# A change to a kernel

A Trainium2 kernel in raw Bass. Each change is traced through the code before it is run; then its result is given, and at the end why.

## The inputs

From the reference program:

~~~python
D_MODEL = 1024
BATCH = 1
SEQ = 256
DEPTH = 1
HEAD_DIM = 64
RWKV_HEADS = 6
RWKV_W = RWKV_HEADS * HEAD_DIM
D_DECAY_LORA = 64
D_AAA_LORA = 64
D_GATE_LORA = 128
RWKV_SPLITS = (RWKV_W, RWKV_W, RWKV_W, D_DECAY_LORA, D_AAA_LORA, D_GATE_LORA)
RWKV_COLS = sum(RWKV_SPLITS)
GN_EPS = 64e-5
NSA_Q_HEADS = 6
NSA_KV_GROUPS = 2
NSA_Q_PER_KV = NSA_Q_HEADS // NSA_KV_GROUPS
NSA_W = NSA_Q_HEADS * HEAD_DIM
NSA_KV_W = NSA_KV_GROUPS * HEAD_DIM
NSA_N_BRANCH = 3
NSA_SPLITS = (NSA_W,) + (NSA_KV_W,) * 6 + (NSA_Q_HEADS * NSA_N_BRANCH,)
NSA_COLS = sum(NSA_SPLITS)
CMP_LEN = 32
CMP_STRIDE = 16
CMP_HIDDEN = 128
SEL_LEN = 64
SEL_TOPK = 16
WINDOW = 512
Q_BLOCK = 64
FORCED_BONUS = 1e3
NEG_INF = -1e30
S5_GROUPS = 16
S5_CH = 16
S5_W = S5_GROUPS * S5_CH
S5_STATE = 64
DT_MIN = 0.001
DT_MAX = 0.1
D_MIX = RWKV_W + NSA_W + S5_W
N_IN = RWKV_COLS + NSA_COLS + S5_W
D_FF = 2816
CONV_W = 3
PLE_DIM = 256
NORM_EPS = 1e-6
DEPTH_2 = 2
N_POOL_LAYERS = DEPTH_2 // 2
ATTN_BLOCK = 128
def setup_inputs(seed=0):
    out = dict(first_inputs(seed))
    for name, value in second_inputs(seed + 1).items():
        if name != "x":
            out[name + "_2"] = value
    return out
def setup_inputs(seed=0):
    import zlib
    import numpy as np
    out = dict(_drawn_inputs(seed))
    spreads = {}
    factors = {'post_mix_norm': 3.738,
     'pre_ffn_norm': 3.498,
     'post_ffn_norm': 4.765,
     'rw_k_k': 7.73,
     'rw_k_a': 4.228,
     'rw_gn_w': 4.828,
     'rw_gn_b': 4.522,
     'cmp_pe_k': 64.0,
     'cmp_pe_v': 8.0,
     's5_lam_re': 64.0,
     's5_lam_im': 25.6,
     's5_log_dt': 26.544,
     's5_b_re': 36.896,
     's5_b_im': 35.752,
     's5_c_re': 36.808,
     's5_c_im': 36.28,
     'conv_b': 3.578,
     'ple_norm': 8.0,
     'ada_b_2': 3.27,
     'norm1_g_2': 7.089,
     'norm2_g_2': 4.892,
     'pool_scale_2': 3.654,
     'kv_norm_g_2': 8.0,
     'kv_ada_b_2': 8.0,
     'ffn_conv_b_2': 8.0}
    for name, (base, spread) in spreads.items():
        noise = np.random.default_rng([zlib.crc32(name.encode()), seed]).standard_normal(out[name].shape)
        drawn = base * np.exp(spread * noise) if base else spread * noise
        out[name] = __import__('jax').numpy.asarray(drawn.astype(out[name].dtype))
    for name, factor in factors.items():
        out[name] = (out[name] * factor).astype(out[name].dtype)
    return out
~~~

## The kernel

This version passes the check below. Parts that the changes do not touch are left out, as marked.

~~~python
import itertools
import math
from contextlib import ExitStack
import concourse.bass as bass
from concourse import mybir
F32 = mybir.dt.float32
F32R = mybir.dt.float32r
ALU = mybir.AluOpType
ACT = mybir.ActivationFunctionType
AX = mybir.AxisListType
P = 128
T = 256
D = 1024
KT = D // P
FF = 2816
FT = FF // P
# ... lines 17 to 42 left out
class Ledger:
    def __init__(self, eng, own):
        self.eng, self.own, self.count, self.open = eng, own, {}, {}
    def emit(self, ins, signal=None, value=None):
        signal = signal or self.own
        ins.then_inc(signal, 1)
        self.count[signal.name] = value or self.count.get(signal.name, 0) + 1
        self.open[signal.name] = (signal, self.count[signal.name])
# ... lines 51 to 54 left out
def two_block_kernel(nc, a, out):
    ctx = ExitStack()
    with ctx:
        sems = {}
        def sem(name):
            if name not in sems:
                sems[name] = ctx.enter_context(nc.semaphore(name))
            return sems[name]
# ... lines 63 to 108 left out
        hn = place("hn", HN, F32, KT, T)
# ... lines 110 to 185 left out
        eb, sqb, yb = at(6656, KT, T), at(8704, KT, T), at(10752, KT, T)
# ... lines 187 to 195 left out
        hn2 = at(14400, KT, T)
# ... lines 197 to 249 left out
        def kmaj(w, c0, c1, k0=0, k1=KT):
            return w.rearrange("(k p) n -> p k n", p=P)[:, k0:k1, c0:c1]
        def k256(w, i, k0=0, k1=KT):
            return [kmaj(w, 256 * i, 256 * i + 256, k0, k1)]
# ... lines 254 to 287 left out
        for f in range(3):
# ... lines 289 to 292 left out
            for m in range(4):
                for i in range(3):
                    chunk_src["down", f, m, i] = k256(ffn_down[f], m, 8 * i, min(8 * i + 8, FT))
                    split.add(("down", f, m, i))
# ... lines 297 to 310 left out
                whole = shaped(flat, KT, 256 // n, n)
                return [whole[:, :, i, :] for i in range(256 // n)]
            return [shaped(flat, *chunk_src[key][0].shape[1:])]
        job_no = {}
        psum_ready = sem("psum_ready")
        bank_free = [sem(f"bank_free{b}") for b in range(BANKS)]
        bank_no = {}
# ... lines 318 to 323 stand in the diff
        def given_back(job):
            if job[0] in ("wd", "xs"):
                i = job[1]
                if i in (1, 3):
                    return (sem("h_ready"), KT) if i == 1 else (sem("x_split"), KT * 4)
                if i == 4:
                    return sem("eb_scaled"), KT
# ... lines 331 to 346 left out
        def freed(job):
            return given_back(job) or (bank_free[bank_no[job]], free_rank[job])
# ... lines 349 to 375 left out
        def _(pe):
# ... lines 377 to 379 left out
            ada_open, held = [False], set()
            last_in, ranks, turn_of = {}, [0] * BANKS, [0]
            ADA_BANK = BANKS - 1
            def numbered(job, bank):
                job_no[job] = len(job_no)
                bank_no[job], last_in[bank] = bank, job
                if not given_back(job):
                    ranks[bank] += 1
                    free_rank[job] = ranks[bank]
                current[0] = job
            def emptied(bank):
                if bank in last_in:
                    pe.wait_ge(*freed(last_in[bank]))
            def next_bank():
                while turn_of[0] in held or turn_of[0] == ADA_BANK and ada_open[0]:
                    turn_of[0] = (turn_of[0] + 1) % BANKS
                bank = turn_of[0]
                turn_of[0] = (bank + 1) % BANKS
                emptied(bank)
                return bank
            def opened(job):
                bank = next_bank()
                numbered(job, bank)
                return banks[:, bank, :]
            def held_back():
                bank = next_bank()
                held.add(bank)
                return bank
            begun = set()
            def in_turn(key):
                if key not in chunk_no:
                    slot = len(chunk_no) % SLOTS
                    chunk_no[key] = len(chunk_no)
                    landed_count[slot] += 16 * len(chunk_src[key])
                    chunk_landed[key] = (landed[slot], landed_count[slot])
                    if key in split:
                        split_no[key] = len(split_no)
            def chunk(key):
                if key not in begun:
# ... lines 419 to 422 left out
                    elif key in split:
# ... lines 424 to 433 left out
            def copied(job):
                pe.wait_ge(*freed(job))
            def mm(o, l, r, start=True, stop=True, **k):
                return nc.tensor.matmul(o, l, r, start=start, stop=stop, **k)
            def close(ins, jobs=1):
                ins.then_inc(psum_ready, jobs)
# ... lines 440 to 465 left out
                                        k == 0, k == KT - 1)
                close(last)
            def split_rows(job, outs, key, x):
                b = opened(job)
                w = chunk(key)
                for cols_, cut in outs:
                    for k in range(KT):
# ... lines 473 to 481 stand in the diff
                for n, k in enumerate(ks):
                    pe.wait_ge(sem("x_high"), KT * (rnd + 1) + n + 1)
                    for b, (w_lo, w_hi) in todo:
                        mm(b, w_hi[:, k, :], high[:, k, :], start=(n == 0), stop=False)
                        mm(b, w_lo[:, k, :], high[:, k, :], start=False, stop=False)
                for t, (b, (_, w_hi)) in enumerate(todo):
                    for n, k in enumerate(ks):
# ... lines 489 to 499 stand in the diff
                if ks[-1] == KT - 1:
                    close(last)
            def spread(i, scratch=True):
                for x in range(3 if scratch else 0):
                    opened(("xs", i, x))
                b = opened(("wd", i))
                pe.wait_ge(sem("rs_small"), NORM_ORDER.index(i) + 1)
                for s in range(2):
                    last = mm(b[:, s * P:s * P + P], rs_of(i)[:, 2 + s:3 + s].broadcast_to([P, P]), ident[:, :])
# ... lines 509 to 515 stand in the diff
                    split_tile(*tiles[7], x)
                    return
                last_tile(tiles[7][0], tiles[7][1], x, ms)
            def last_tile(job, key, x, ms):
                b = opened(job)
# ... lines 521 to 533 stand in the diff
                mean_square_of(i, opened(("ms", i)), sq, tuple(range(KT)))
            def ple(m):
                tile(("pl", m), ("ple", 0), 128 * m, pT, kts=2)
            ada_used = [0]
            def ada(n=1):
                for _ in range(n):
                    if ada_left:
                        i = ada_left[0]
# ... lines 542 to 548 left out
                        if final:
                            numbered(("adas", late_one), ADA_BANK)
# ... lines 551 to 568 left out
            def ada_columns(late_one=False):
                copied(("adas", late_one))
# ... lines 571 to 580 left out
            mean_square(0, hn)
# ... lines 582 to 587 left out
            first_tiles(-1, zt[:2], xz)
# ... lines 589 to 608 left out
            copied(("bT",))
            copied(("cT",))
            for i in range(2):
                copied(("u", i))
# ... lines 613 to 624 left out
            def compressed_hidden():
                b = opened(("cmq",))
                w1 = [chunk(("cmp", v))[0] for v in range(2)]
                for i in range(4):
                    copied(("kc", i))
# ... lines 630 to 645 left out
            def compressed_keys():
                copied(("cmph",))
# ... lines 648 to 653 left out
            def compressed_scores():
                copied(("kcT",))
                for i in range(3):
                    copied(("q", i))
# ... lines 658 to 682 left out
            def nsa_values(i):
                s, g = i // 6, (i % 6) // 3
                copied(("np", i))
# ... lines 686 to 691 left out
            def compressed_values():
# ... lines 693 to 695 left out
                copied(("vc",))
                for s in range(2):
                    copied(("ct", s))
# ... lines 699 to 711 left out
            for j in range(8):
# ... lines 713 to 716 left out
                elif j == 1:
                    copied(("cmq",))
                    turn(("cmph",), [chid])
                elif j == 2:
                    compressed_keys()
                elif j == 3:
                    compressed_scores()
                    for i in range(4):
                        copied(("kd", i))
                    nsa_scores(0)
                elif j >= 5:
# ... lines 728 to 733 left out
            for i in range(3, 12):
# ... lines 735 to 745 left out
                elif i == 7:
# ... lines 747 to 753 left out
                elif i == 8:
# ... lines 755 to 758 left out
                elif i == 10:
# ... lines 760 to 780 left out
            def inverse_step(name, lw, rw):
                for s in range(2):
                    if name == "Y1":
                        pe.wait_ge(sem("tri_ready"), s + 1)
                    for p in range(2):
                        if name in ("Ya", "Yb"):
                            pe.wait_ge(sem("tri_low"), 4)
                        for needed in INV_NEEDS[name]:
                            copied((needed, s, p))
                        b = opened((name, s, p))
                        for c in range(3):
                            o = b[:, c * P:c * P + P]
                            if rw is None:
# ... lines 794 to 797 left out
            def masked_values(s):
                for p in range(2):
                    copied(("MT", s, p))
                for x in range(4):
                    copied(("tk", s, x))
# ... lines 803 to 808 left out
            def solved(s):
                copied(("mv", s))
                for p in range(2):
                    copied(("T32", s, p))
# ... lines 813 to 816 left out
            def blocks(s):
                for p in range(2):
                    copied(("au", s, p))
# ... lines 820 to 832 left out
            def receptance(s):
                for p in range(2):
                    copied(("Rb", s, p))
# ... lines 836 to 841 left out
            def state(q):
                s, r = q // 4, q % 4
                copied(("E", s, r))
                copied(("H", 0, 0) if q == 1 else ("st", q - 1))
# ... lines 846 to 850 left out
            def outputs(s):
                for p in range(2):
                    copied(("Rk", s, p))
# ... lines 854 to 862 left out
                copied(("st", 3 if s == 0 else 6))
                copied(("rt", s))
# ... lines 865 to 875 left out
            for s in range(2):
                for p in range(2):
                    copied(("N", s, p))
            for name, lw, rw, _add, _dst in INV:
# ... lines 880 to 882 left out
                elif name == "Ya":
                    tokens_out(0, (2, 3))
                elif name == "Yb":
                    gram("MT", 0)
                elif name in ("T8", "T16"):
# ... lines 888 to 912 left out
            for s in range(2):
                copied(("ol", s))
# ... lines 915 to 929 left out
            for i in range(2):
                copied(("glu", i))
            for c in range(3):
                copied(("oT", c))
# ... lines 934 to 940 left out
            projection(0, "out", "out", (hn_lo, hn_hi), (1, sqb), (3, 4, 5, 6, 7, 0, 1, 2))
# ... lines 942 to 944 left out
            def ffn(f, first, ms):
                tiles = [((nm, f, 2 * i + x), (nm, f, i), 128 * x) for i in range(FT // 2) for nm in ("ug", "uu")
                         for x in range(2)]
                first_tiles(first, tiles[:4], (hn_lo, hn_hi))
                for t in tiles[4:]:
                    split_tile(*t, (hn_lo, hn_hi))
                for m in range(4):
                    if f == 0 and m == 2:
                        b = opened(("ms", 4))
                        pe.wait_ge(sem("eb_sum"), 1)
                        for s in range(2):
                            last = mm(b[:, s:s + 1], hn[:, 0, s * P:s * P + P], ones_mean[:, 0:1], start=(s == 0),
                                      skip_group_check=True)
# ... lines 958 to 971 stand in the diff
                        for i in range(2):
                            for k in range(n):
                                t = 8 * c + k
                                if m == 0 and i == 0:
                                    pe.wait_ge(sem("act_split"), FT * f + t + 1)
# ... lines 977 to 989 stand in the diff
                ple(m)
            mean_square(2, hn)
            ple(6)
            ple(7)
            spread(2)
            ffn(0, 1, (3, sqb))
            projection(2, "pg", "pleg", (hn_lo, hn_hi))
            mean_square(5, hn)
            spread(5)
            def grouped(gq):
                for i in range(2):
                    copied(("pi", 2 * gq + i))
# ... lines 1002 to 1008 left out
            def pooled(gq):
                for s in range(2):
                    copied(("pv", gq, s))
# ... lines 1012 to 1016 left out
            tiles = [(("pi", m), ("pin", m // 2), 128 * (m % 2)) for m in range(8)]
            first_tiles(3, tiles[:4], (hn_lo, hn_hi))
            split_tile(*tiles[4], (hn_lo, hn_hi))
            pe.wait_ge(sem("bands_ready"), 1)
            grouped(0)
            split_tile(*tiles[5], (hn_lo, hn_hi))
            grouped(1)
            pooled(0)
            split_tile(*tiles[6], (hn_lo, hn_hi))
            pooled(1)
            grouped(2)
            split_tile(*tiles[7], (hn_lo, hn_hi))
# ... lines 1029 to 1031 left out
            projection(4, "po", "pout", (eT_lo, eT_hi), (6, hn))
            ffn(1, 5, (7, hn))
# ... lines 1034 to 1058 left out
            def dil_scores(i):
                hp, s = i // 2, i % 2
                c, y, nk = hp // 2, hp % 2, P * (s + 1)
                if s == 0:
                    for br in range(3):
                        copied(("dk", c, br, y))
                        copied(("dq", c, br, y))
# ... lines 1066 to 1084 left out
            def dil_values(i):
                hp, s = i // 2, i % 2
                c = hp // 2
                for x in range(2):
                    for kt in range(s + 1):
                        copied(("dp", i, x, kt))
                if i % 4 == 0:
                    for br in range(3):
                        for x in range(2):
                            copied(("dv", c, br, x))
# ... lines 1095 to 1103 left out
            first_tiles(6, [(("dk", 0, br, i), ("kv", 4 * br), 128 * i) for br in range(2) for i in range(2)],
# ... lines 1105 to 1116 left out
            def out_passes(m, bank, ks):
                w = chunk(("do", m // 2))
                cut = slice(128 * (m % 2), 128 * (m % 2) + 128)
                for k in ks:
                    last = three_passes(banks[:, bank, 0:T], [v[:, k, cut] for v in w], (hn_lo[:, k, :], hn_hi[:, k, :]),
                                        k == 0, k == KT - 1)
                return last
            out_banks = []
            def out_begun(n):
                pe.wait_ge(sem("x_high"), KT * 9 + 6)
                pe.wait_ge(sem("x_split"), KT * 9 + 6)
                for _ in range(n):
                    out_banks.append(held_back())
                    out_passes(len(out_banks) - 1, out_banks[-1], range(6))
# ... lines 1131 to 1144 left out
                    for n in range(2):
                        in_turn(("do", n))
                    ada()
                if i == 14:
                    ada_columns(True)
                if i >= 14:
                    out_begun(2)
            dil_values(15)
# ... lines 1153 to 1162 stand in the diff
            for s in range(2):
                for f in range(2):
                    for k in range(4):
                        if s == 0:
                            pe.wait_ge(sem("hn_ready"), 4 * f + k + 1)
                    turn(("fin", 2 * s + f), [hn[:, 4 * f + k, s * P:s * P + P] for k in range(4)])
        def taker(eng):
            def take(job):
                eng.wait_ge(psum_ready, job_no[job] + 1)
                return bank_of(job)
            return take
        def norm_slots(i):
            if ("xs", i, 0) not in job_no:
                return []
            return [bank_of(("xs", i, x))[:, 0:T] for x in range(3)]
        second_slots = [bank_of(("xs", 7, x))[:, 0:T] for x in (1, 2)]
# ... lines 1179 to 1345 left out
        def _(dve):
            led = Ledger(dve, sem("dve_own"))
            v = nc.vector
            take0 = taker(dve)
            ada_jobs = [("adc", False), ("adc", True)]
            settle = led.settle
            def modulation_before(job):
                while ada_jobs and job_no[ada_jobs[0]] < job_no[job]:
                    aj = ada_jobs.pop(0)
                    i0, n = (LATE_ADA[0], len(LATE_ADA)) if aj[1] else (0, 28)
                    b = shaped(take0(aj)[:, 0:4 * n], 4, n)
# ... lines 1357 to 1367 left out
            def take(job):
                modulation_before(job)
                return take0(job)
# ... lines 1371 to 1373 left out
            def tt(o, x, y, op, signal=None, value=None):
                led.emit(v.tensor_tensor(o, x, y, op), signal, value)
            def ts(o, x, s1, op0, s2=None, op1=ALU.bypass, signal=None, value=None):
                led.emit(v.tensor_scalar(o, x, s1, s2, op0, op1) if s2 is not None else
# ... lines 1378 to 1384 left out
            MUL, ADD, SUB = ALU.mult, ALU.add, ALU.subtract
            def low_part(n, low, x, high):
                dve.wait_ge(sem("x_high"), KT + n + 1)
                tt(low, x, high.bitcast(F32), SUB, sem("x_split"))
            led.emit(v.memset(stage[:, :, :], 0.0), sem("stage_clear"))
            led.emit(v.memset(cond_pad[:, :, :], 0.0))
            led.emit(v.memset(eps_col, EPS), sem("stage_clear"))
# ... lines 1392 to 1397 stand in the diff
                return take(("wd", i))[:, 0:T], norm_slots(i)
            def scaled_parts(i, gain, rnd, high, low, signal, shift=None, slots=None):
                wide, x = slots or norm_scale(i)
                n = len(x)
                for step in range(KT + n - 1):
                    if step < KT:
                        k = step
                        if k >= n:
                            dve.wait_ge(sem("x_split"), KT * (rnd + 1) + k - n + 1)
                        stt(x[k % n], h[:, k, :], gain(k), wide, MUL, MUL, signal)
                    if step >= n - 1:
                        k = step - n + 1
                        y = x[k % n]
                        dve.wait_ge(sem("x_high"), KT * (rnd + 1) + k + 1)
                        if shift is None:
# ... lines 1413 to 1425 left out
            placed(("ms", 0))
# ... lines 1427 to 1578 left out
            for j in range(8):
# ... lines 1580 to 1602 left out
                elif j == 4:
# ... lines 1604 to 1616 left out
                elif j > 4:
# ... lines 1618 to 1626 left out
            for i in range(3, 12):
# ... lines 1628 to 1630 left out
                if i == 5:
# ... lines 1632 to 1635 left out
                    for m in range(2):
                        b = take(("glu", m))
                        tt(hn[:, 6 + m, :], b[:, 0:T], s5g[:, m, :], MUL, *freed(("glu", m)))
                elif i == 6:
# ... lines 1640 to 1653 left out
                elif i == 7:
# ... lines 1655 to 1662 left out
                elif i == 8:
# ... lines 1664 to 1668 left out
                elif i == 9:
# ... lines 1670 to 1684 left out
                elif i == 10:
# ... lines 1686 to 1711 left out
            for name, _l, _r, add, to in INV:
                for s in range(2):
                    for p in range(1 if add is None else 2):
                        b = take((name, s, p))
                        if add is None:
# ... lines 1717 to 1729 left out
            for k in range(3, 8):
                low_part(k - 3, hn_lo[:, k, :], hn[:, k, :], hn_hi[:, k, :])
# ... lines 1732 to 1791 left out
            def add_normed(i, gain, y):
                wide, x = norm_scale(i)
                scaled = []
                for k in range(KT + 1):
                    if k < KT:
# ... lines 1797 to 1799 left out
                        scaled.append(led.count["dve_own"])
                    if k:
                        own_done(scaled[k - 1])
                        tt(h[:, k - 1, :], h[:, k - 1, :], x[(k - 1) % 3], ADD, sem("h_ready"))
            def add_normed_split(i, gain, y, rnd, high, low):
                wide, x = norm_scale(i)
                scaled = []
                for k in range(KT + 2):
                    if k < KT:
                        if k >= 3:
                            dve.wait_ge(sem("x_split"), KT * (rnd + 1) + k - 2)
                        stt(x[k % 3], y[:, k, :], col(gain, k), wide, MUL, MUL)
                        scaled.append(led.count["dve_own"])
                    if 1 <= k <= KT:
                        own_done(scaled[k - 1])
# ... lines 1815 to 1818 left out
            def ffn(f):
                W0, B0, n = (row0["conv_w"], row0["conv_b"], 44) if f == 0 else \
                    (row0["fconv_w"] + 66 * (f - 1), row0["fconv_b"] + 22 * (f - 1), 22)
                def in_psum(j):
                    return bank_of(("ug", f, j))[:, T:2 * T] if f == 0 else bank_of(("uu", f, j))[:, 0:T]
# ... lines 1824 to 1836 left out
                def convolved(x, j, between=None):
# ... lines 1838 to 1843 left out
                    first_tap = led.count["dve_own"]
                    if between is not None:
                        act_low(between)
                    dve.wait_ge(sem("dve_own"), first_tap)
# ... lines 1848 to 1855 left out
                    if f == 0:
                        convolved(1, j + 1, j)
                    else:
                        act_low(j)
                    product(j + 1)
                act_low(FT - 1)
                if f:
# ... lines 1863 to 1870 stand in the diff
                                             (1, 1, cols("norm1", 8, 8)))):
                c0 = 48 * l + 8 * sc
                stt(gsc[:, 8 * n:8 * n + 8], mod[:, c0:c0 + 8], 1.0, gn, ADD, MUL, sem("gains"))
            ffn(0)
            dve.wait_ge(sem("eb_squares"), 4)
            for n in (4, 2, 1):
                tt(hn[:, 0:n, :], hn[:, 0:n, :], hn[:, n:2 * n, :], ADD, sem("eb_sum") if n == 1 else None)
# ... lines 1878 to 1883 left out
            settle()
            for br in (1, 2):
                m = bdist[:, br, :, :]
                ts(m, m.bitcast(mybir.dt.int32), 1.0, ALU.min, FAR, MUL)
            settle()
            for br in (1, 2):
                tt(bdist[:, br, :, :], bdist[:, br, :, :], dist[:, :, :], ALU.max)
# ... lines 1891 to 1896 stand in the diff
            gated = []
            for m in range(KT + 1):
                if m < KT:
                    dve.wait_ge(sem("pg_act"), m + 1)
                    g = bank_of(("pg", m))[:, 0:T]
                    stt(g, g, 1.0, eb[:, m, :], ADD, MUL)
                    gated.append((g, led.count["dve_own"]))
                if m:
                    g, n = gated[m - 1]
                    own_done(n)
# ... lines 1907 to 1911 left out
            def pooled(m):
                dve.wait_ge(sem("pp_scaled"), m + 1)
                low_part(32 + m, eT_lo[:, m, :], bank_of(("pp", m))[:, T:2 * T], eT_hi[:, m, :])
# ... lines 1915 to 1917 left out
                pooled(m)
            grouped(2)
            pooled(4)
            pooled(5)
            grouped(3)
            pooled(6)
            pooled(7)
# ... lines 1925 to 1930 stand in the diff
            settle()
            wide, _ = modulated(7, 2, 6, hn_lo, hn_hi, 96)
            dve.wait_ge(sem("x_split"), KT * 8)
            modulated(7, 3, 7, hn2_lo, hn2_hi, 48, slots=(wide, second_slots))
            slopes48 = dilated_slopes(48)
            def dil_bias(i):
                hp, s = i // 2, i % 2
# ... lines 1938 to 1979 left out
                    dil_inverse(i + 1)
                if i == 13:
                    for m in range(6):
                        low_part(64 + m, hn_lo[:, m, :], attn[:, m, :], hn_hi[:, m, :])
            dil_out(15)
            for m in (6, 7):
                low_part(64 + m, hn_lo[:, m, :], attn[:, m, :], hn_hi[:, m, :])
# ... lines 1987 to 1992 stand in the diff
            settle()
            wide, _ = norm_scale(9)
            for k in range(KT):
                stt(hn[:, k, :], h[:, k, :], col("final", k), wide, MUL, MUL, sem("hn_ready"))
            for s in range(2):
                b = take(("fin", 2 * s))
                copy(outt[:, s, 0:512], b, *freed(("fin", 2 * s)))
        @block.scalar
        def _(act_):
            led = Ledger(act_, sem("act_own"))
            take0 = taker(act_)
            sum_jobs = [("adas", False), ("adas", True)]
            settle = led.settle
            def af(o, x, func=ACT.Identity, signal=None, value=None, **k):
                led.emit(nc.scalar.activation(o, x, func, **k), signal, value)
            def sums_before(job):
                while sum_jobs and job_no[sum_jobs[0]] < job_no[job]:
                    aj = sum_jobs.pop(0)
                    af(late_sums if aj[1] else sums, take0(aj), ACT.Identity, *freed(aj))
# ... lines 2012 to 2014 left out
            def reach(job, limit=99):
                sums_before(job)
                while high_done[0] < len(split_order) and limit:
                    limit -= 1
                    n = high_done[0]
                    key = split_order[n]
                    before = [split_order[n - HI_SLOTS]] if n >= HI_SLOTS else []
                    earlier = before + chunk_order[max(0, chunk_no[key] - SLOTS):max(0, chunk_no[key] - SLOTS + 1)]
                    home_free = ("au", 1, 1) if n < 2 else ("ol", 1)
                    if any(used_at[x] >= job_no[job] for x in earlier) or job_no[job] <= job_no[home_free]:
                        break
                    if n in (0, 2):
                        act_.wait_ge(psum_ready, job_no[home_free] + 1)
                    if n < 2:
                        act_.wait_ge(*freed(("T32", 1, 0)))
                        act_.wait_ge(*freed(("T32", 1, 1)))
                    for x in before:
                        act_.wait_ge(*chunk_used[x])
                    act_.wait_ge(*chunk_landed[key])
                    raw, _, high = chunk_flat(key)
                    af(high, raw, ACT.Identity, sem("hi_ready"))
                    high_done[0] += 1
# ... lines 2037 to 2044 stand in the diff
            act_.wait_ge(sem("stage_clear"), 2)
            stage_rows(act_, soon[1::2], sem("soon_in"))
            def sqrt_table():
                settle()
                af(drv[:, 21:22], eps_col, ACT.Sqrt)
            def squares(dst_, after, between=()):
                sqrt_table()
                for k0, k1 in ((0, 2), (2, 4), (4, 6), (6, 7), (7, 8)):
                    if k0 // 2 < len(between):
                        ple(between[k0 // 2])
# ... lines 2055 to 2060 stand in the diff
            def high_parts(i, n, high, bias=lambda k: None, slots=None):
                x = slots or norm_slots(i)
                for k in range(KT):
                    act_.wait_ge(sem("x_scaled"), KT * n + k + 1)
                    high_part(high[:, k, :], x[k % len(x)], **({} if bias(k) is None else {"bias": bias(k)}))
            squares(hn, lambda k: act_.wait_ge(*freed(("xT", k // 2))))
            def early_high(c):
                if c >= 2:
# ... lines 2069 to 2109 left out
            jobs = [(rw, i) for i in range(11)] + [(q_, i) for i in range(3)]
            by_chunk = [jobs[2 * c:2 * c + 2] for c in range(7)] + [[(vtok_, 0), (vtok_, 1)]] + \
# ... lines 2112 to 2133 left out
            for s in range(2):
                reach(("cs", 1, 1))
                act_.wait_ge(sem("cmp_shifted"), s + 1)
                af(csc[:, s, :, 0:NCMP], csc[:, s, :, 0:NCMP], ACT.Exp, sem("cmp_exp"))
            def nsa_exp(i):
                s, u = i // 6, i % 2
                nk = P * (s + 1)
                reach(("ns", i))
# ... lines 2142 to 2153 left out
            for i in range(12):
# ... lines 2155 to 2157 left out
                if i == 3:
                    for f in range(2):
                        for j in range(4 * f, 4 * f + 4):
                            reach(("y5", j))
                            act_.wait_ge(*freed(("y5", j)))
                        af(ygel[:, f, :], ygel[:, f, :], ACT.Gelu_apprx_tanh, sem("ygel_ready"))
                elif i == 5:
# ... lines 2165 to 2167 left out
                elif i == 6:
# ... lines 2169 to 2171 left out
                elif i == 7:
# ... lines 2173 to 2178 left out
                    reach(("gp", 2))
# ... lines 2180 to 2183 left out
                elif i == 8:
                    reach(("kks", 2))
                    act_.wait_ge(sem("kk_rec"), 1)
                    af(W[5], W[5], ACT.Sqrt, sem("kk_root"))
            for c in range(3):
                b = take(("oT", c))
                high_part(hn_hi[:, 3 + c, :], b[:, 0:T])
                af(hn[:, 3 + c, :], b[:, 0:T], ACT.Identity, *freed(("oT", c)))
            for m in range(2):
                gone(("glu", m))
                high_part(hn_hi[:, 6 + m, :], hn[:, 6 + m, :])
# ... lines 2195 to 2204 left out
            for name, _l, _r, add, dst_ in INV:
                if add is None:
                    for s in range(2):
                        b = take((name, s, 1))
                        af(tmat(s, dst_)[:, 1], shaped(b[:, 0:384], 3, P), ACT.Identity, *freed((name, s, 1)))
# ... lines 2210 to 2221 left out
            reach(("rt", 1))
            outputs(1)
            def ple(m):
                b = take0(("pl", m))
                af(eb[:, m, :], b[:, 0:T], ACT.Identity, *freed(("pl", m)))
            for c in range(3):
                af(zs[:, 3 + c, :], take0(("gm", c))[:, 0:T], ACT.Square, sem("gn_sq"))
            for c in range(3):
                af(zs[:, c, :], bank_of(("gm", c))[:, 0:T], ACT.Identity, *freed(("gm", c)))
            sqrt_table()
            b = take0(("gv",))
            af(gn_small[:, 0].rearrange("p a b c -> p (a b c)"), b[:, 0:12], ACT.Sqrt, *freed(("gv",)), bias=gn_eps_col)
            ple(0)
            ple(1)
            reach(("gw", 2), 1)
# ... lines 2237 to 2247 stand in the diff
            def modulate(i, n, high, sh, slots=None):
                high_parts(i, n, high, lambda k: mod[:, sh + k:sh + k + 1], slots)
            def ffn(f):
                W0, B0, n = (row0["conv_w"], row0["conv_b"], 44) if f == 0 else \
                    (row0["fconv_w"] + 66 * (f - 1), row0["fconv_b"] + 22 * (f - 1), 22)
                def own(x, j):
                    b = take((("ug", "uu")[x], f, j))
                    if j >= 2:
# ... lines 2256 to 2259 left out
                def gated(j):
                    reach(("uu", f, j))
                    t = ct[:, j % 2, 0, :]
                    if f == 0:
                        act_.wait_ge(sem("conv_done"), j + 1)
                        af(bank_of(("ug", f, j))[:, T:2 * T], t, ACT.Gelu_apprx_tanh, sem("gate_act"))
                    else:
                        act_.wait_ge(*freed(("ug", f, j)))
                        af(t, t, ACT.Silu, sem("gate_act"))
                for j in range(0, FT, 2):
                    own(0, j)
                    own(0, j + 1)
                    gated(j)
                    if f == 0:
                        own(1, j)
# ... lines 2275 to 2281 stand in the diff
            root(2)
            ple(6)
            ple(7)
            high_parts(2, 1, hn_hi)
            ffn(0)
# ... lines 2287 to 2295 stand in the diff
                act_.wait_ge(sem("h_ready"), 8 + k + 1)
                high_part(hn_hi[:, k, :], x[k % 3])
                af(h[:, k, :], x[k % 3], ACT.Identity, sem("h_copied"))
            for m in range(8):
                b = take(("pg", m))
                af(b[:, 0:T], b[:, 0:T], ACT.Tanh, sem("pg_act"), scale=0.5)
            squares(hn, h_at(2))
# ... lines 2303 to 2321 left out
            pool_in(6)
            for m in (2, 3):
                pooled(m)
            grouped(2)
            pool_in(7)
            for m in (4, 5):
                pooled(m)
# ... lines 2329 to 2339 stand in the diff
            modulate(7, 5, hn2_hi, 48, second_slots)
            def keys_out(c, br, i):
                b = take(("dk", c, br, i))
                af(dk[:, c % 2, 2 * br + i, :], b[:, 0:T], ACT.Identity, *freed(("dk", c, br, i)))
            def values_out(c, br, s):
                b = take(("dv", c, br, s))
                af(dv[:, c % 2, s, br, :], b[:, 0:T], ACT.Identity, *freed(("dv", c, br, s)))
# ... lines 2347 to 2371 left out
            def dil_exp(i):
                s = i % 2
                reach(("db" if s else "da", i, 1))
# ... lines 2375 to 2378 left out
            def attention_high(ks):
                for k in ks:
                    for s in range(2):
                        gone(("dy", 2 * k + s))
# ... lines 2383 to 2386 left out
            for i in range(16):
                if i >= 2:
                    act_.wait_ge(psum_ready, job_no["dy", i - 2] + 1)
                for x in range(2):
                    b = take(("dp", i, x, 0))
                    af(dpt[i % 2][x][:, 0:3, :], shaped(b[:, 0:384], 3, P), ACT.Identity, *freed(("dp", i, x, 0)))
                if i < 15:
                    dil_exp(i + 1)
                for _ in range(SHARES[i] if i else 0):
                    next(coming, None)
# ... lines 2397 to 2407 stand in the diff
                af(outt[:, s, 512:1024], b, ACT.Identity, *freed(("fin", 2 * s + 1)))
_INS = ['x', 'p', 'pre_mix_norm', 'post_mix_norm', 'pre_ffn_norm', 'post_ffn_norm', 'w_in', 'w_out', 'shift_mu',
        'rw_w0', 'rw_w2', 'rw_a0', 'rw_a2', 'rw_g2', 'rw_k_k', 'rw_k_a', 'rw_r_k', 'rw_gn_w', 'rw_gn_b', 'cmp_pe_k',
        'cmp_pe_v', 'cmp_w1_k', 'cmp_w2_k', 'cmp_w1_v', 'cmp_w2_v', 's5_lam_re', 's5_lam_im', 's5_log_dt', 's5_b_re',
        's5_b_im', 's5_c_re', 's5_c_im', 's5_d', 's5_w_glu', 'w_up', 'conv_w', 'conv_b', 'w_down', 'w_ple', 'ple_norm',
        'w_ple_gate', 'c_2', 'ada_w_2', 'ada_b_2', 'norm1_g_2', 'norm2_g_2', 'pool_w_in_2', 'pool_w_grp_2',
        'pool_scale_2', 'pool_w_out_2', 'kv_norm_g_2', 'kv_ada_w_2', 'kv_ada_b_2', 'w_kv_2', 'attn_w_q_2',
# ... lines 2415 to 2430 left out
~~~

## The check

Each version is built for the chip and then run in the instruction-level simulator with its race detector on. The run must end, and the outputs must be finite and agree with the reference within bounds. A version can fail by a data race, a semaphore race, a deadlock, NaN or inf, wrong values, a read of memory that it has not written, or a refusal by the build. The simulator fills memory that was never written with NaN and refuses most reads of bytes that still belong to an earlier tile.

## Change 1, to the kernel above

~~~diff
--- before.py
+++ after.py
@@ -318,6 +318,11 @@
         def bank_of(job):
             return banks[:, bank_no[job], :]
         NORM_ORDER = (0, 1, 2, 4, 3, 5, 6, 7, 8, 9)
+        SUMMED = (1, 3, 6, 7, 8, 9)
+        square_base, square_count = {}, 0
+        for i in NORM_ORDER:
+            square_base[i] = square_count
+            square_count += 8 if i in SUMMED else 0 if i == 4 else 5
         def rs_of(i):
             return rs[:, 4:8] if i == 4 else rs[:, 0:4]
         free_rank = {}
@@ -473,9 +478,11 @@
                         last = three_passes(b[:, cols_], [v[:, k, cut] for v in x], [v[:, k, :] for v in w],
                                             k == 0, k == KT - 1)
                 close(last)
-            def first_tiles(rnd, jobs, x, ks=tuple(range(KT))):
+            def first_tiles(rnd, jobs, x, ks=tuple(range(KT)), ms=None):
                 low, high = x
                 todo = []
+                if ms is not None:
+                    opened(("acc", ms))
                 for job, key, c0 in jobs:
                     b = opened(job)[:, 0:T]
                     todo.append((b, [v[:, :, c0:c0 + P] for v in chunk(key)]))
@@ -489,11 +496,15 @@
                         if t == 0:
                             pe.wait_ge(sem("x_split"), KT * (rnd + 1) + n + 1)
                         last = mm(b, w_hi[:, k, :], low[:, k, :], start=False, stop=(n == KT - 1))
-                    close(last)
+                    close(last, 2 if ms is not None and t == 0 else 1)
             def mean_square_of(i, b, sq, ks):
                 for k in ks:
-                    if k % 2 == 0 or k == KT - 1:
-                        pe.wait_ge(sem("squares"), 5 * (i - (i > 4)) + (1, 1, 2, 2, 3, 3, 4, 5)[k])
+                    if i in SUMMED and k == 0:
+                        copied(("acc", i))
+                    elif i in SUMMED:
+                        pe.wait_ge(sem("squares"), square_base[i] + k + 1)
+                    elif k % 2 == 0 or k == KT - 1:
+                        pe.wait_ge(sem("squares"), square_base[i] + (1, 1, 2, 2, 3, 3, 4, 5)[k])
                     for s in range(2):
                         last = mm(b[:, s:s + 1], sq[:, k, s * P:s * P + P], ones_mean[:, 0:1],
                                   start=(k == s == 0), stop=(k == KT - 1), skip_group_check=True)
@@ -509,7 +520,7 @@
                 close(last, 4 if scratch else 1)
             def projection(rnd, name, key, x, ms=None, ks=tuple(range(KT))):
                 tiles = [((name, m), (key, m // 2), 128 * (m % 2)) for m in range(8)]
-                first_tiles(rnd, tiles[:4], x, ks)
+                first_tiles(rnd, tiles[:4], x, ks, ms[0] if ms else None)
                 for t in tiles[4:7]:
                     split_tile(*t, x)
                 if ms is None:
@@ -521,13 +532,12 @@
                 current_job = current[0]
                 b_ms = opened(("ms", ms[0]))
                 current[0] = current_job
-                mean_square_of(ms[0], b_ms, ms[1], (0, 1, 2, 3, 4, 5))
                 w = chunk(key)
                 for k in range(KT):
                     last = three_passes(b[:, 0:T], [v[:, k, 128:256] for v in w], [v[:, k, :] for v in x],
                                         k == 0, k == KT - 1)
                 close(last)
-                mean_square_of(ms[0], b_ms, ms[1], (6, 7))
+                mean_square_of(ms[0], b_ms, ms[1], (0, 6, 7))
                 if ms[0] != 1:
                     spread(ms[0])
             def mean_square(i, sq):
@@ -958,14 +968,14 @@
                         close(last)
                     if f == 0 and m == 3:
                         spread(4, False)
+                    if m == 0:
+                        opened(("acc", ms[0]))
                     outs = [opened(("down", f, 2 * m + i)) for i in range(2)]
                     if m == 3:
                         current_job = current[0]
                         b_ms = opened(("ms", ms[0]))
                         current[0] = current_job
                     for c in range(3):
-                        if m == 3 and c:
-                            mean_square_of(ms[0], b_ms, ms[1], (0, 1, 2, 3) if c == 1 else (4, 5))
                         key = ("down", f, m, c)
                         w = chunk(key)
                         n = chunk_src[key][0].shape[1]
@@ -977,13 +987,13 @@
                                 last = three_passes(outs[i][:, 0:T], [v[:, k, i * P:i * P + P] for v in w],
                                                     (act_lo[:, t, :], act_hi[:, t, :]), t == 0, t == FT - 1)
                             if c == 2:
-                                close(last)
+                                close(last, 2 if m == i == 0 else 1)
                         if c < 2:
                             last.then_inc(sem("down_used"), 1)
                             down_used[0] += 1
                             chunk_used[key] = (sem("down_used"), down_used[0])
                             used_at[key] = job_no["down", f, 2 * m] - 0.5
-                mean_square_of(ms[0], b_ms, ms[1], (6, 7))
+                mean_square_of(ms[0], b_ms, ms[1], (0, 6, 7))
                 spread(ms[0], f < 2)
             ada_columns()
             for m in (3, 4, 5):
@@ -1153,10 +1163,11 @@
             out_begun(2)
             pe.wait_ge(sem("x_high"), KT * 10)
             pe.wait_ge(sem("x_split"), KT * 10)
+            opened(("acc", 8))
             for m, bank in enumerate(out_banks):
                 numbered(("dw", m), bank)
                 held.remove(bank)
-                close(out_passes(m, bank, (6, 7)))
+                close(out_passes(m, bank, (6, 7)), 1 if m else 2)
             split_tile(("dw", 6), ("do", 3), 0, (hn_lo, hn_hi))
             last_tile(("dw", 7), ("do", 3), (hn_lo, hn_hi), (8, hn2))
             ffn(2, 9, (9, hn))
@@ -1392,6 +1403,19 @@
             led.emit(v.memset(gn_eps_col, GN_EPS))
             def own_done(n):
                 dve.wait_ge(sem("dve_own"), n)
+            summed_at = {}
+            def add_square(i, k, sq):
+                acc = bank_of(("acc", i))[:, 0:T]
+                dve.wait_ge(sem("squares"), square_base[i] + k + 1)
+                if k == 1:
+                    take(("acc", i))
+                else:
+                    own_done(summed_at[i, k - 1])
+                if k < 5:
+                    tt(acc, sq[:, k, :], acc, ADD)
+                    summed_at[i, k] = led.count["dve_own"]
+                else:
+                    tt(sq[:, 0, :], sq[:, k, :], acc, ADD, *freed(("acc", i)))
             def norm_scale(i):
                 placed(("ms", i))
                 rec(rs_of(i)[:, 2:4], rs_of(i)[:, 0:2], sem("rs_small"))
@@ -1863,8 +1887,12 @@
                     for m in range(8):
                         b = take(("down", f, m))
                         stt(h[:, m, :], b[:, 0:T], mc(f - 1, 5, m), h[:, m, :], MUL, ADD, *freed(("down", f, m)))
+                        if 2 <= m <= 6:
+                            add_square(7 if f == 1 else 9, m - 1, hn)
             def modulated(i, n, rnd, low, high, shift, **k):
                 return scaled_parts(i, lambda k: gsc[:, 8 * n + k:8 * n + k + 1], rnd, high, low, sem("x_scaled"), shift, **k)
+            for k in range(1, 6):
+                add_square(1, k, sqb)
             add_normed(1, "post_mix", yb)
             scaled_parts(2, lambda k: col("pre_ffn", k), 1, hn_hi, hn_lo, sem("x_scaled"))
             for n, (l, sc, gn) in enumerate(((0, 1, cols("norm1", 8)), (0, 4, cols("norm2", 8)), (2, 1, cols("kv_norm", 8)),
@@ -1891,6 +1919,8 @@
             wide, _ = norm_scale(4)
             for k in range(KT):
                 stt(eb[:, k, :], eb[:, k, :], col("ple_norm", k), wide, MUL, MUL, sem("eb_scaled"))
+            for k in range(1, 6):
+                add_square(3, k, sqb)
             add_normed_split(3, "post_ffn", yb, 2, hn_hi, hn_lo)
             dve.wait_ge(sem("h_copied"), KT)
             settle()
@@ -1925,6 +1955,8 @@
             for m in range(8):
                 b = take(("po", m))
                 stt(h[:, m, :], b[:, 0:T], mc(0, 2, m), h[:, m, :], MUL, ADD, *freed(("po", m)))
+                if 2 <= m <= 6:
+                    add_square(6, m - 1, hn)
             settle()
             modulated(6, 1, 5, hn_lo, hn_hi, 24)
             ffn(1)
@@ -1987,6 +2019,8 @@
             for m in range(8):
                 b = take(("dw", m))
                 stt(h[:, m, :], b[:, 0:T], mc(1, 2, m), h[:, m, :], MUL, ADD, *freed(("dw", m)))
+                if 2 <= m <= 6:
+                    add_square(8, m - 1, hn2)
             settle()
             modulated(8, 4, 9, hn_lo, hn_hi, 72)
             ffn(2)
@@ -2037,8 +2071,8 @@
             def take(job):
                 reach(job)
                 return take0(job)
-            def gone(job):
-                reach(job)
+            def gone(job, limit=99):
+                reach(job, limit)
                 act_.wait_ge(*freed(job))
             def high_part(x_hi, x, **k):
                 af(x_hi, x, ACT.Identity, sem("x_high"), **k)
@@ -2055,6 +2089,12 @@
                     for k in range(k0, k1):
                         after(k)
                     af(dst_[:, k0:k1, :], h[:, k0:k1, :], ACT.Square, sem("squares"))
+            def summed_squares(i, dst_, after):
+                sqrt_table()
+                for k in range(KT):
+                    after(k)
+                    o = dst_[:, k, :] if k else take0(("acc", i))[:, 0:T]
+                    af(o, h[:, k, :], ACT.Square, sem("squares"))
             def root(i):
                 b = take0(("ms", i))
                 af(rs_of(i)[:, 0:2], b[:, 0:2], ACT.Sqrt, *freed(("ms", i)), bias=eps_col)
@@ -2237,11 +2277,12 @@
             for c in range(3):
                 act_.wait_ge(sem("mix_rw"), c + 1)
                 high_part(hn_hi[:, c, :], bank_of(("gw", c))[:, 0:T])
-            def out_squares(jobs, y, k0=0):
+            def out_squares(i, jobs, y, k0=0):
                 sqrt_table()
                 for k, job in enumerate(jobs, k0):
-                    b = take(job)
-                    af(sqb[:, k, :], b[:, 0:T], ACT.Square, sem("squares") if k % 2 or k == 6 else None)
+                    b = take(job) if k < 6 else take0(job)
+                    o = sqb[:, k, :] if k else take0(("acc", i))[:, 0:T]
+                    af(o, b[:, 0:T], ACT.Square, sem("squares"))
                     af(y[:, k, :], b[:, 0:T], ACT.Identity, *freed(job))
             def h_at(n):
                 return lambda k: act_.wait_ge(sem("h_ready"), 8 * n + k + 1)
@@ -2275,7 +2316,7 @@
                     gated(j + 1)
                     if f == 0:
                         own(1, j + 1)
-            out_squares([("out", m) for m in range(8)], yb)
+            out_squares(1, [("out", m) for m in range(8)], yb)
             root(1)
             ple(2)
             squares(hn, h_at(0), (3, 4, 5))
@@ -2287,9 +2328,9 @@
             act_.wait_ge(psum_ready, job_no["uu", 0, FT - 1] + 1)
             for k in range(0, KT, 2):
                 af(hn[:, k:k + 2, :], eb[:, k:k + 2, :], ACT.Square, sem("eb_squares"))
-            out_squares([("down", 0, m) for m in range(4)], yb)
+            out_squares(3, [("down", 0, m) for m in range(4)], yb)
             root(4)
-            out_squares([("down", 0, m) for m in range(4, 8)], yb, 4)
+            out_squares(3, [("down", 0, m) for m in range(4, 8)], yb, 4)
             root(3)
             x = norm_slots(3)
             for k in range(KT):
@@ -2329,11 +2370,11 @@
             grouped(3)
             for m in (6, 7):
                 pooled(m)
-            squares(hn, lambda k: gone(("po", k)))
+            summed_squares(6, hn, lambda k: gone(("po", k), 99 if k < 6 else 0))
             root(6)
             modulate(6, 3, hn_hi, 24)
             ffn(1)
-            squares(hn, lambda k: gone(("down", 1, k)))
+            summed_squares(7, hn, lambda k: gone(("down", 1, k), 99 if k < 6 else 0))
             root(7)
             modulate(7, 4, hn_hi, 96)
             reach(("dk", 0, 0, 0))
@@ -2397,11 +2438,11 @@
                 if i == 13:
                     attention_high(range(6))
             attention_high((6, 7))
-            squares(hn2, lambda k: gone(("dw", k)))
+            summed_squares(8, hn2, lambda k: gone(("dw", k), 99 if k < 6 else 0))
             root(8)
             modulate(8, 6, hn_hi, 72)
             ffn(2)
-            squares(hn, lambda k: gone(("down", 2, k)))
+            summed_squares(9, hn, lambda k: gone(("down", 2, k), 99 if k < 6 else 0))
             root(9)
             for s in range(2):
                 b = take(("fin", 2 * s + 1))
~~~

### Trace

1. The diff, hunk by hunk.
- `SUMMED`, `square_base`: start values of the `squares` semaphore for each norm.
- `first_tiles`: opens a PSUM job `("acc", ms)` before the first tile; the first close adds 2 to `psum_ready`.
- `mean_square_of`: for a summed norm, k=0 waits for `("acc", i)` to be freed; other k wait on `squares`.
- `projection`, `last_tile`: pass `ms`; the early matmuls over k 0..5 go, and (0, 6, 7) stay.
- `ffn` on PE: at m=0 opens `("acc", ms[0])`; the close for m=i=0 adds 2; the final mean square uses (0, 6, 7).
- Dilated output: opens `("acc", 8)`, and the first close adds 2.
- DVE: `add_square` adds SBUF squares into the acc bank; k=5 writes `sq[:, 0, :]` and frees the bank. Calls are added for norms 1, 3, 6, 7, 8, 9.
- ACT: `gone` gets a limit; `summed_squares` and `out_squares` write square 0 into the acc bank and increment `squares` at every k.

2. Semaphore `squares`. `NORM_ORDER` gives bases 0:0, 1:5, 2:13, 4:18, 3:18, 5:26, 6:31, 7:39, 8:47, 9:55. The ACT calls run 0 (5), 1 (8), 2 (5), 3 (4 and 4), 5 (5), then 6, 7, 8, 9 (8 each). Norm 4 uses `eb_squares` and adds 0. Norm 3, k=7 waits for 18+8=26, which is the count after its last square. The counts agree.

3. Is `psum_ready` consistent? In `first_tiles`, acc gets number n and the first tile n+1; `close(last, 2 ...)` moves the count from n to n+2. `take` of acc waits for n+1, met by that close. In `ffn`, `close(last, 2 if m == i == 0 else 1)` does the same. For `("acc", 8)`, `1 if m else 2` does so at m=0. This holds.

4. Operands of `add_square`. `tt(acc, sq[:, k, :], acc, ADD)` has one PSUM input and one SBUF input with fp32 output. The Trainium skill (PSUM page) permits a VectorE instruction one tensor input from PSUM and requires 4-byte writes there. Both are met. For k=1 the wait is `square_base+2`, so ACT's write of square 0 in the bank and of `sq[:, 1]` are complete. For k=2, `own_done(summed_at[i, 1])` orders the read of acc after its write. For k=5 the result goes to `sq[:, 0, :]`, and PE waits by `copied(("acc", i))`. No gap is seen.

5. Can the longer life of the acc bank stop PE in `projection(0, ...)`? `opened` calls `next_bank`, which advances one bank at a time and runs `emptied(bank)`. The skill gives PSUM 8 banks of 2 KiB, and `fin` fills 512 fp32 of one, so `BANKS` is at most 8. With 8: acc in r+0, out0..out6 in r+1..r+7, and out7 returns to r+0. PE then waits for acc 1 freed. By then out0..out5 are closed. ACT's `out_squares` squares them and DVE runs `add_square(1, k, sqb)` for k=1..5 before `add_normed(1, ...)`, so no later PE job is needed. With the ada bank skipped, out6 comes back instead, still after out5. This closes.

6. Norms 7 and 9 in `ffn(1)` and `ffn(2)`: acc, d0..d6 take 8 banks and d7 returns to acc's bank (d6 when seven are in turn). Adding k=5 needs down 5, closed already. DVE calls it inside its down loop at m=6, where `take(("down", f, 6))` comes first. With d6 coming back to acc's bank, that take would wait for d6; this happens only if the ada bank is still open, and the state lines are left out. With 8 in turn, d6 needs no acc bank: DVE takes d6, which closes together with d7 after c=2. But `outs` opens both d6 and d7 before the matmuls.

7. That last point is followed for f=1. PE at m=3 runs `opened(("down", 1, 6))` into r+7, then `opened(("down", 1, 7))` into r+0, whose last job is acc 7, so PE waits for acc 7 freed. The freeing is `add_square(7, 5, hn)`, called as `m - 1` = 5 at m=6, after `take(("down", 1, 6))`. Down 6 has no matmul yet. DVE waits for `psum_ready` from down 6, PE waits for DVE. That is a cycle, with eight or seven banks alike.

8. Norm 3 in `ffn(0, 1, (3, sqb))` comes earlier. Jobs in issue order: m=0 opens acc 3, d0, d1; m=1 opens d2, d3; m=2 opens `("ms", 4)` first, then d4, d5; m=3 calls `spread(4, False)` first, which opens `("wd", 4)`. Banks with eight in turn: acc r+0, d0 r+1, d1 r+2, d2 r+3, d3 r+4, ms4 r+5, d4 r+6, d5 r+7, wd4 r+0. No bank is held here, as `held_back` is used only by `out_begun`. So PE waits in `emptied` for acc 3 freed before it makes wd4.

9. Who frees acc 3? Only `add_square(3, 5, sqb)` on DVE. It stands after `wide, _ = norm_scale(4)`, whose return runs `take(("wd", 4))`, a wait for `psum_ready` from wd4. DVE's queue is in order, so no add of norm 3 can start before it. PE waits for DVE, and DVE waits for PE.

10. Does skipping the ada bank rescue it? With seven in turn: acc r+0, d0..d3, ms4, d4 fill seven, and d5 returns to acc's bank. Freeing acc needs square 5, made by ACT from d5 itself. That is again a cycle. Fewer banks only bring the return earlier. The loop body for m has no other `opened` before wd4, so the count stands for any starting turn. The visible part of `given_back` names only `wd` and `xs`; its other lines are left out, and nothing printed gives acc another release.

11. Remaining places. Norm 6: acc, po0..po6, then po7 on acc's bank; DVE takes po6, already closed by `split_tile`, so it closes with eight banks. Norm 8: the acc bank is followed by dw6, dw7 and ms in other banks; no early return.

12. Weighing. The `squares` counts, operand rules and read-after-write waits hold. The cycle in steps 8 and 9 depends on program order and bank rotation alone, not on timing, and is met before that of step 7. Forecast: the kernel stops in the first feed-forward's down projection, PE waiting on acc 3's bank and DVE on wd4.

Verdict before the run: it deadlocks (chance of passing: 4 in 100).

### Result

The version deadlocked.

~~~text
DeadlockException: Deadlock detected!
simulate(): machine quiescent with 37 timeline(s) still parked — deadlock:
  core 0 I-11527: parked on SemWait { wait: SyncWait { sync_type: semaphore, id: 150, ant_name: Some("down_used"), wait_mode: sem_ge_imm, wait_value: Some(7), wait_reg: None }, receive_overhead_ns: 0 }
  core 0 I-12309: parked on SemWait { wait: SyncWait { sync_type: semaphore, id: 164, ant_name: Some("hi_ready"), wait_mode: sem_ge_imm, wait_value: Some(39), wait_reg: None }, receive_overhead_ns: 35 }
  core 0 I-14003: parked on SemWait { wait: SyncWait { sync_type: semaphore, id: 100, ant_name: Some("psum_ready"), wait_mode: sem_ge_imm, wait_value: Some(317), wait_reg: None }, receive_overhead_ns: 7 }
[cut]
~~~

## Trying a fix

Steps 8 and 9 found it: `wd4` needs acc 3's bank. `down_used` 7 is due only in m=3, past `spread(4, False)`; `hi_ready` 39 and `psum_ready` 317 likely starve behind it; the cut hides owners. Norm 3's adds must precede `norm_scale(4)`; step 7's cycle and the `po` loop need the same.

~~~diff
--- before.py
+++ after.py
@@ -1886,8 +1886,8 @@
                 if f:
                     for m in range(8):
+                        if 2 <= m <= 6:
+                            add_square(7 if f == 1 else 9, m - 1, hn)
                         b = take(("down", f, m))
                         stt(h[:, m, :], b[:, 0:T], mc(f - 1, 5, m), h[:, m, :], MUL, ADD, *freed(("down", f, m)))
-                        if 2 <= m <= 6:
-                            add_square(7 if f == 1 else 9, m - 1, hn)
             def modulated(i, n, rnd, low, high, shift, **k):
                 return scaled_parts(i, lambda k: gsc[:, 8 * n + k:8 * n + k + 1], rnd, high, low, sem("x_scaled"), shift, **k)
@@ -1917,9 +1917,9 @@
             for br in (1, 2):
                 tt(bdist[:, br, :, :], bdist[:, br, :, :], dist[:, :, :], ALU.max)
+            for k in range(1, 6):
+                add_square(3, k, sqb)
             wide, _ = norm_scale(4)
             for k in range(KT):
                 stt(eb[:, k, :], eb[:, k, :], col("ple_norm", k), wide, MUL, MUL, sem("eb_scaled"))
-            for k in range(1, 6):
-                add_square(3, k, sqb)
             add_normed_split(3, "post_ffn", yb, 2, hn_hi, hn_lo)
             dve.wait_ge(sem("h_copied"), KT)
@@ -1954,8 +1954,8 @@
             pooled(7)
             for m in range(8):
+                if 2 <= m <= 6:
+                    add_square(6, m - 1, hn)
                 b = take(("po", m))
                 stt(h[:, m, :], b[:, 0:T], mc(0, 2, m), h[:, m, :], MUL, ADD, *freed(("po", m)))
-                if 2 <= m <= 6:
-                    add_square(6, m - 1, hn)
             settle()
             modulated(6, 1, 5, hn_lo, hn_hi, 24)
~~~

Norm 3's fifth add now needs only `down` 5, closed before `wd4` is opened. In the later loops the add of k=5 follows the release of job 5 and precedes the take of job 6, so the reused bank can be emptied. No semaphore count changes. The risk is a later fault that the stop hid, such as a high part that ACT no longer prepares once `reach` is skipped for jobs 6 and 7, or a left-out line that reuses a bank. Chance of passing: 77 in 100.

The patched version passed the check.

The pass confirms that the first stop is gone; no hunk was tested alone, and the patched version was not run on a chip. It cures the cycle and keeps the change, giving up the chance to run `norm_scale(4)` before norm 3's adds. The k=5 add had to come first because it frees the bank, and the adds of k=1 to 4 with it, since each reads the sum of the one before; the other way out is another bank for `wd4`. The patch does not remove the cycle that step 10 finds with seven banks in turn, so the pass also shows that seven were not in turn there. The `po` loop "need the same" is false with eight banks, by step 11.

## Why change 1 failed

The rule comes from the code: `emptied` reissues a bank only after its last job is freed, so no engine may queue that release behind a take of the job that reuses the bank, or of any job that PE closes only after it has asked for that bank. Before the change every square went to SBUF, and no acc job held a bank. The waits are real instructions, and the Trainium skill's page on debugging hangs lists unsatisfiable semaphore waits as a cause, so a chip would hang too (not run).

The trace in hindsight. The forecast was right, and steps 8 and 9 decided it. Step 6 says "this happens only if the ada bank is still open": that is true of d6 coming back to acc's bank, but false of the blocked take, since DVE's take waits for down 6 with either bank count, as step 7 corrects. Its "closes together with d7" is false: at c = 2 the i = 0 close comes before the i = 1 close. The cycle of step 7 is real by the code but was never reached; the patched version adds k=5 before it takes down 6. A stop at norm 3 means that PE had got past `projection(0, ...)` of step 5, which it runs first. Steps 5, 8 and 11 rest on the left-out value of `BANKS`; step 10 covers seven in turn for norm 3.

To carry over. When a long-lived job joins a rotating bank allocator, count the jobs opened before it is freed, and check that the instruction freeing it does not depend, directly or by queue order, on the job that reuses its bank or on any work that the allocating engine issues after it asks for that bank.
